# A change to a kernel

A Trainium2 kernel in Tile. Each change is traced through the code before it is run; then its result is given, and at the end why.

## The inputs

From the reference program:

~~~python
D_MODEL = 4096
BATCH = 1
SEQ = 256
DEPTH = 1
HEAD_DIM = 64
MIX_WIDTH = D_MODEL
RWKV_WIDTH = 3 * D_MODEL // 8
FOX_WIDTH = 3 * D_MODEL // 8
MEM_WIDTH = D_MODEL // 4
RWKV_HEADS = RWKV_WIDTH // HEAD_DIM
FOX_HEADS = FOX_WIDTH // HEAD_DIM
MEM_HEADS = 4
MEM_HEAD_DIM = MEM_WIDTH // MEM_HEADS
N_MEM = 256
DECAY_LORA = 128
ICLR_LORA = 128
Q_BLOCK = 128
RMS_EPS = 1e-6
GN_EPS = 64e-5
RWKV_SHIFT_SPLITS = [RWKV_WIDTH, RWKV_WIDTH, RWKV_WIDTH, DECAY_LORA, ICLR_LORA]
RWKV_SHIFT_WIDTH = 3 * RWKV_WIDTH + DECAY_LORA + ICLR_LORA
REST_SPLITS = [RWKV_WIDTH, FOX_WIDTH, FOX_WIDTH, FOX_WIDTH, FOX_HEADS, FOX_WIDTH, MEM_WIDTH, MEM_WIDTH]
REST_WIDTH = RWKV_WIDTH + 4 * FOX_WIDTH + FOX_HEADS + 2 * MEM_WIDTH
IN_WIDTH = RWKV_SHIFT_WIDTH + REST_WIDTH
kernel_name = "hymba_rwkv7_fox_memxattn_layer"
_first_inputs = setup_inputs
_narrow_inputs = setup_inputs
~~~

The reference program's inputs, by name, type and shape:

~~~text
x: float32 [1, 256, 4096]
mem: float32 [1, 256, 4096]
g_pre: float32 [1, 4096]
w_in: float32 [1, 4096, 14616]
mu_rwkv: float32 [1, 4864]
w0: float32 [1, 1536]
w_decay_up: float32 [1, 128, 1536]
a0: float32 [1, 1536]
w_iclr_up: float32 [1, 128, 1536]
k_k: float32 [1, 1536]
k_a: float32 [1, 1536]
r_k: float32 [1, 24, 64]
ln_x_w: float32 [1, 1536]
ln_x_b: float32 [1, 1536]
b_f: float32 [1, 24]
g_mem: float32 [1, 4096]
w_mem_kv: float32 [1, 4096, 2048]
w_out: float32 [1, 4096, 4096]
g_post: float32 [1, 4096]
~~~

## The kernel

This version passes the check below.

~~~python
from contextlib import ExitStack
import numpy as np
import concourse.bass as bass
import concourse.tile as tile
from concourse import mybir
F32 = mybir.dt.float32
F32R = mybir.dt.float32r
AF = mybir.ActivationFunctionType
ALU = mybir.AluOpType
AX = mybir.AxisListType
PSUM = bass.MemoryType.PSUM
P = 128
T = 256
D = 4096
KT = D // P
HD = 64
NH = 24
NPAIR = NH // 2
WID = NH * HD
CH = 64
NCH = T // CH
RMS_EPS = 1e-6
GN_EPS = 64e-5
DECAY_C = float(np.exp(-0.5))
NEG = -3.0e38
O_R, O_K, O_V, O_WL, O_AL = 0, 1536, 3072, 4608, 4736
O_GR, O_FQ, O_FK, O_FV, O_FL, O_GF, O_MQ, O_GM = (
    4864, 6400, 7936, 9472, 11008, 11032, 12568, 13592)
def _tiles_order():
    t = [("mem", 128 * i) for i in range(8)]
    for h in range(4):
        t += [("in", O_MQ + 256 * h + 128 * j) for j in range(2)]
        t += [("in", O_GM + 256 * h + 128 * j) for j in range(2)]
    t += [("in", O_WL), ("in", O_AL)]
    for g in range(6):
        for o in (O_R, O_K, O_V, O_GR):
            t += [("in", o + 256 * g + 128 * j) for j in range(2)]
        for p in (2 * g, 2 * g + 1):
            t += [("in", o + 128 * p) for o in (O_FQ, O_FK, O_GF)]
    return t
W_TILES = _tiles_order()
W_INDEX = {k: i for i, k in enumerate(W_TILES)}
Y_ORDER = list(range(24, 32)) + list(range(0, 24))
C_ID, C_MASK, C_CAUS, C_BLK, C_TRI, C_X0, C_ONE, C_SEL, C_END = 0, 128, 256, 384, 512, 640, 896, 1024, 1048
def _constants():
    c = np.zeros((P, C_END), np.float32)
    i = np.arange(P)
    c[:, C_ID:C_ID + P] = np.eye(P)
    s, t = (i % CH)[:, None], np.arange(CH)[None, :]
    c[:, C_MASK:C_MASK + CH] = s < t
    c[:, C_MASK + CH:C_MASK + 2 * CH] = s <= t
    c[:, C_CAUS:C_CAUS + P] = np.where(i[None, :] <= i[:, None], 0.0, NEG)
    c[:, C_BLK:C_BLK + P] = (i[:, None] // HD) == (i[None, :] // HD)
    c[:, C_TRI:C_TRI + P] = i[:, None] <= i[None, :]
    dup = (i % 32) // 8
    x0 = np.zeros((P, 32, 8), np.float32)
    for d in range(4):
        for k in range(8):
            x0[dup == d, d * 8 + k, k] = 1.0
    c[:, C_X0:C_X0 + 256] = x0.reshape(P, 256)
    c[:, C_ONE:C_ONE + P] = 1.0
    for k in range(NH):
        c[k, C_SEL + k] = c[NH + k, C_SEL + k] = 1.0
    return c
_PCOLS = [("g_pre", 32), ("g_mem", 32), ("mu_rwkv", 38), ("w0", 12), ("a0", 12), ("k_k", 12),
          ("k_a", 12), ("r_k", 12), ("ln_x_w", 12), ("ln_x_b", 12)]
P_OFF = {}
_o = 0
for _n, _w in _PCOLS:
    P_OFF[_n] = _o
    _o += _w
P_END = _o
def pack(inputs):
    f = {k: np.ascontiguousarray(v) for k, v in inputs.items()}
    w_in = f["w_in"].reshape(D, -1)
    w_mem = f["w_mem_kv"].reshape(D, -1)
    w_out = f["w_out"].reshape(D, D)
    x = f["x"].reshape(T, D)
    mem = f["mem"].reshape(T, D)
    wT = np.empty((len(W_TILES), P, KT, P), np.float32)
    for i, (src, off) in enumerate(W_TILES):
        w = w_in if src == "in" else w_mem
        wT[i] = w[:, off:off + P].reshape(KT, P, P).transpose(1, 0, 2)
    wN = np.empty((2, P, KT, 512), np.float32)
    for i in range(2):
        wN[i] = w_mem[:, 1024 + 512 * i:1536 + 512 * i].reshape(KT, P, 512).transpose(1, 0, 2)
    wV = np.empty((6, P, KT, 256), np.float32)
    for i in range(6):
        wV[i] = w_in[:, O_FV + 256 * i:O_FV + 256 * i + 256].reshape(KT, P, 256).transpose(1, 0, 2)
    wO = np.empty((8, P, KT, 512), np.float32)
    wo = w_out.reshape(KT, P, D)[Y_ORDER]
    for i in range(8):
        wO[i] = wo[:, :, 512 * i:512 * i + 512].transpose(1, 0, 2)
    wL = np.ascontiguousarray(w_in[:, O_FL:O_FL + NH].reshape(KT, P, NH).transpose(1, 0, 2))
    lora = np.stack([f["w_decay_up"].reshape(P, 6, 256), f["w_iclr_up"].reshape(P, 6, 256)], axis=2)
    par = np.concatenate([f[n].reshape(w, P).T for n, w in _PCOLS], axis=1)
    return {
        "x": x, "mem": mem,
        "xT": np.ascontiguousarray(x.T.reshape(KT, P, T).transpose(1, 0, 2)),
        "memT": np.ascontiguousarray(mem.T.reshape(KT, P, T).transpose(1, 0, 2)),
        "wT": wT, "wN": wN, "wV": wV, "wO": wO, "wL": wL,
        "lora": np.ascontiguousarray(lora),
        "par": np.ascontiguousarray(par),
        "b_f": f["b_f"].reshape(1, NH),
        "g_post": f["g_post"].reshape(1, D),
        "cst": _constants(),
    }
def f32(ap):
    return ap.bitcast(F32)
class Layer:
    def __init__(self, tc, a, ctx, dbg=None):
        self.tc, self.nc, self.a, self.dbg = tc, tc.nc, a, dbg or {}
        pool = lambda **k: ctx.enter_context(tc.tile_pool(**k))
        self.cp = pool(name="cp", bufs=1)
        self.wp = pool(name="wp", bufs=3)
        self.p4 = pool(name="p4", bufs=16)
        dr = pool(name="dr", bufs=1, space=bass.MemoryType.DRAM)
        self.ydram = [dr.tile([P, 4, T], F32, name=f"yd{i}") for i in range(8)]
        self.ncum = dr.tile([NH, T], F32, name="ncum")
        self.pj = pool(name="pj", bufs=4, space=PSUM)
        self.bg = pool(name="bg", bufs=4, space=PSUM)
    def slot(self, name, dt=F32):
        return self.p4.tile([P, 4, T], dt, tag="p4", name=name)
    def psb(self, name):
        return self.bg.tile([P, 512], F32, tag="bg", name=name)
    def setup(self):
        nc, cp = self.nc, self.cp
        self.cst = cp.tile([P, C_END], F32, name="cst")
        self.par = cp.tile([P, P_END], F32, name="par")
        self.eps = cp.tile([P, 2], F32, name="eps")
        nc.vector.memset(self.eps[:, 0:1], RMS_EPS)
        nc.vector.memset(self.eps[:, 1:2], GN_EPS)
        self.ident = self.cst[:, C_ID:C_ID + P]
        self.blk = self.cst[:, C_BLK:C_BLK + P]
        self.ones = self.cst[:, C_ONE:C_ONE + P]
    def prm(self, name, i, rows=slice(0, P)):
        o = P_OFF[name] + i
        return self.par[rows, o:o + 1]
    def wsplit(self, src, shape, name):
        nc = self.nc
        raw = self.wp.tile(shape, F32, tag="raw", name=f"raw{name}", bufs=4)
        nc.sync.dma_start(raw, src)
        wh = self.wp.tile(shape, F32R, tag="wh", name=f"wh{name}")
        wl = self.wp.tile(shape, F32R, tag="wl", name=f"wl{name}")
        nc.scalar.activation(wh, raw, AF.Copy)
        nc.vector.tensor_tensor(wl, raw, f32(wh), ALU.subtract)
        return wh, wl
    def proj_t(self, key, xs, name):
        nc = self.nc
        i = W_INDEX[key]
        ps = self.pj.tile([P, 512], F32, tag="pj", name=f"pj{name}")
        o = ps[:, 0:T]
        for j in range(4):
            with self.tc.high_priority(offset=self.ahead):
                wh, wl = self.wsplit(self.a["wT"][i, :, 8 * j:8 * j + 8, :], [P, 8, P], f"{name}_{j}")
            for k in range(8):
                kt = 8 * j + k
                xh, xl = (s[kt // 4][:, kt % 4, :] for s in xs)
                nc.tensor.matmul(o, wh[:, k, :], xh, start=(kt == 0), stop=False)
                nc.tensor.matmul(o, wh[:, k, :], xl, start=False, stop=False)
                nc.tensor.matmul(o, wl[:, k, :], xh, start=False, stop=(kt == KT - 1))
        return o
    def proj_n(self, src, xs, name):
        nc = self.nc
        nco = src.shape[2]
        kc = 1024 // nco
        ps = [self.pj.tile([P, 512], F32, tag="pj", name=f"pn{name}_{t}")[:, 0:nco] for t in range(2)]
        for j in range(KT // kc):
            with self.tc.high_priority(offset=self.ahead):
                wh, wl = self.wsplit(src[:, kc * j:kc * j + kc, :], [P, kc, nco], f"n{name}_{j}")
            for k in range(kc):
                kt = kc * j + k
                for t in range(2):
                    xh, xl = (s[kt // 4][:, kt % 4, P * t:P * t + P] for s in xs)
                    nc.tensor.matmul(ps[t], xh, wh[:, k, :], start=(kt == 0), stop=False)
                    nc.tensor.matmul(ps[t], xh, wl[:, k, :], start=False, stop=False)
                    nc.tensor.matmul(ps[t], xl, wh[:, k, :], start=False, stop=(kt == KT - 1))
        return ps
    def rstd_of(self, src, pool, name):
        nc = self.nc
        ss = self.cp.tile([P, 2, 4], F32, name=f"ss{name}")
        for t in range(2):
            for q in range(4):
                st = pool.tile([P, 1024], F32, tag="xraw", name=f"nat{name}{t}{q}", bufs=3)
                nc.sync.dma_start(st, src[P * t:P * t + P, 1024 * q:1024 * q + 1024])
                nc.scalar.activation(st, st, AF.Square, accum_out=ss[:, t, q:q + 1])
        r = self.cp.tile([P, 2], F32, name=f"r{name}")
        nc.vector.tensor_reduce(r, ss, AX.X, ALU.add)
        nc.scalar.activation(r, r, AF.Sqrt, bias=self.eps[:, 0:1], scale=1.0 / D)
        nc.vector.reciprocal(r, r)
        dg = pool.tile([P, T], F32, tag="dg", name=f"dg{name}", bufs=1)
        for t in range(2):
            nc.vector.tensor_scalar(dg[:, P * t:P * t + P], self.ident, r[:, t:t + 1], None, ALU.mult)
        ps = self.psb(f"rb{name}")
        nc.tensor.matmul(ps[:, 0:T], self.ones, dg, start=True, stop=True)
        rb = pool.tile([P, T], F32, tag="rb", name=f"rb{name}", bufs=2)
        nc.scalar.activation(rb, ps[:, 0:T], AF.Copy)
        return r, rb
    def put_y(self, kt, y, g, pool):
        yt = pool.tile([P, T], F32, tag="yt", name=f"yt{kt}", bufs=2)
        self.nc.vector.tensor_tensor(yt, y, g, ALU.mult)
        self.nc.sync.dma_start(self.ydram[kt // 4][:, kt % 4, :], yt)
    def mem_phase(self):
        nc, tc, a = self.nc, self.tc, self.a
        with tc.tile_pool(name="pm", bufs=2) as pm:
            mh = [self.slot(f"mh{i}", F32R) for i in range(8)]
            ml = [pm.tile([P, 4, T], F32R, tag="ml", name=f"ml{i}", bufs=8) for i in range(8)]
            def split(i, src, g, h, l, rb):
                raw = pm.tile([P, 4, T], F32, tag="xraw", name=f"{g}raw{i}", bufs=3)
                nc.sync.dma_start(raw, src[:, 4 * i:4 * i + 4, :])
                for k in range(4):
                    sc = self.prm(g, 4 * i + k)
                    if rb is None:
                        nc.scalar.activation(h[:, k, :], raw[:, k, :], AF.Copy, scale=sc)
                        nc.vector.scalar_tensor_tensor(l[:, k, :], raw[:, k, :], sc, f32(h[:, k, :]),
                                                       ALU.mult, ALU.subtract)
                    else:
                        nc.vector.scalar_tensor_tensor(raw[:, k, :], raw[:, k, :], sc, rb,
                                                       ALU.mult, ALU.mult)
                        nc.scalar.activation(h[:, k, :], raw[:, k, :], AF.Copy)
                        nc.vector.tensor_tensor(l[:, k, :], raw[:, k, :], f32(h[:, k, :]), ALU.subtract)
            nc.sync.dma_start(self.par, a["par"])
            for i in range(8):
                split(i, a["memT"], "g_mem", mh[i], ml[i], None)
            nc.sync.dma_start(self.cst, a["cst"])
            ms = (mh, ml)
            rm, rmb = self.rstd_of(a["mem"], pm, "m")
            mk = [pm.tile([P, 4, T], F32, name=f"mk{i}", bufs=1) for i in range(2)]
            mv = [pm.tile([P, 4, T], F32, name=f"mv{i}", bufs=1) for i in range(2)]
            for i in range(2):
                ps = self.proj_n(a["wN"][i], ms, f"mv{i}")
                for t in range(2):
                    o = mv[t].rearrange("p a b -> p (a b)")[:, 512 * i:512 * i + 512]
                    nc.scalar.activation(o, ps[t], AF.Copy, scale=rm[:, t:t + 1])
            rx, rxb = self.rstd_of(a["x"], pm, "x")
            xh, xl = [], []
            self.xs = (xh, xl)
            def x_piece(i):
                xh.append(self.slot(f"xh{i}", F32R))
                xl.append(self.slot(f"xl{i}", F32R))
                split(i, a["xT"], "g_pre", xh[i], xl[i], rxb)
            for i in range(8):
                ps = self.proj_t(("mem", 128 * i), ms, f"mk{i}")
                nc.vector.tensor_tensor(mk[i // 4][:, i % 4, :], ps, rmb, ALU.mult)
                if i % 2 == 1:
                    x_piece(i // 2)
            for i in range(4, 8):
                x_piece(i)
            self.cum = self.forget_gates(pm)
            for h in range(4):
                q = pm.tile([P, 2, T], F32, tag="q", name=f"mq{h}", bufs=2)
                g = pm.tile([P, 2, T], F32, tag="g", name=f"mg{h}", bufs=2)
                for j in range(2):
                    ps = self.proj_t(("in", O_MQ + 256 * h + 128 * j), self.xs, f"mq{h}{j}")
                    nc.scalar.activation(q[:, j, :], ps, AF.Copy, scale=1.0 / 16.0)
                for j in range(2):
                    ps = self.proj_t(("in", O_GM + 256 * h + 128 * j), self.xs, f"gm{h}{j}")
                    nc.scalar.activation(g[:, j, :], ps, AF.Silu)
                sp = self.psb(f"ms{h}")
                sv = sp.rearrange("p (t m) -> p t m", t=2)
                for t in range(2):
                    for j in range(2):
                        c = 2 * h + j
                        nc.tensor.matmul(sv[:, t, :], q[:, j, P * t:P * t + P], mk[c // 4][:, c % 4, :],
                                         start=(j == 0), stop=(j == 1))
                nm = pm.tile([P, 2], F32, tag="nm", name=f"nm{h}")
                nc.vector.tensor_reduce(nm, sv, AX.X, ALU.max, negate=True)
                pr = pm.tile([P, 2, T], F32, tag="pr", name=f"pr{h}", bufs=1)
                sm = pm.tile([P, 2], F32, tag="sm", name=f"sm{h}")
                for t in range(2):
                    nc.scalar.activation(pr[:, t, :], sv[:, t, :], AF.Exp, bias=nm[:, t:t + 1],
                                         accum_out=sm[:, t:t + 1])
                nc.vector.reciprocal(sm, sm)
                for t in range(2):
                    nc.vector.tensor_scalar(pr[:, t, :], pr[:, t, :], sm[:, t:t + 1], None, ALU.mult)
                tp = self.psb(f"mt{h}")
                tv = tp.rearrange("p (m t) -> p m t", m=2)
                for t in range(2):
                    for m in range(2):
                        nc.tensor.transpose(tv[:, m, P * t:P * t + P], pr[:, t, P * m:P * m + P], self.ident)
                pt = pm.tile([P, 2, T], F32, tag="pt", name=f"pt{h}", bufs=1)
                nc.scalar.activation(pt, tv, AF.Copy)
                op = self.psb(f"mo{h}")
                ov = op.rearrange("p (d t) -> p d t", d=2)
                for d in range(2):
                    for m in range(2):
                        c = 256 * h + 128 * d
                        nc.tensor.matmul(ov[:, d, :], mv[m].rearrange("p a b -> p (a b)")[:, c:c + P],
                                         pt[:, m, :], start=(m == 0), stop=(m == 1))
                for d in range(2):
                    self.put_y(2 * h + d, ov[:, d, :], g[:, d, :], pm)
    def shift_mix(self, ps, mu, out, pr, name):
        nc = self.nc
        pt = pr.tile([P, T + 1], F32, tag="pt", name=f"pt{name}", bufs=2)
        nc.gpsimd.memset(pt[:, 0:1], 0.0)
        nc.scalar.activation(pt[:, 1:T + 1], ps, AF.Copy)
        df = pr.tile([P, T], F32, tag="e", name=f"df{name}", bufs=10)
        nc.vector.tensor_tensor(df, pt[:, 0:T], pt[:, 1:T + 1], ALU.subtract)
        nc.vector.scalar_tensor_tensor(out, df, self.prm("mu_rwkv", mu), pt[:, 1:T + 1], ALU.mult, ALU.add)
    def mix_phase(self):
        nc, tc, a = self.nc, self.tc, self.a
        EV, OD = slice(0, HD), slice(HD, P)
        with tc.tile_pool(name="pr", bufs=1) as pr:
            lr = []
            for n, off, mu in (("wl", O_WL, 36), ("al", O_AL, 37)):
                t = pr.tile([P, T], F32, tag="e", name=n, bufs=10)
                self.shift_mix(self.proj_t(("in", off), self.xs, n), mu, t, pr, n)
                if n == "wl":
                    nc.scalar.activation(t, t, AF.Tanh)
                h = pr.tile([P, T], F32R, name=f"{n}h")
                l = pr.tile([P, T], F32R, name=f"{n}l")
                nc.scalar.activation(h, t, AF.Copy)
                nc.vector.tensor_tensor(l, t, f32(h), ALU.subtract)
                lr.append((h, l))
            with tc.tile_pool(name="pf", bufs=1) as pf:
                for g in range(6):
                    self.rwkv_group(g, lr, pr)
                    self.fox_group(g, pf)
    def rwkv_group(self, g, lr, pr):
        nc, tc, a = self.nc, self.tc, self.a
        EV, OD = slice(0, HD), slice(HD, P)
        half = (EV, OD)
        N = f"r{g}"
        def e(name, shape=(P, T)):
            return pr.tile(list(shape), F32, tag="e", name=f"{name}{N}", bufs=10)
        def c4(ap):
            return ap.rearrange("p (c t) -> p c t", c=NCH)
        Tt = [pr.tile([P, 2, NCH, 2, CH], F32, name=f"T{e_}{N}", tag=f"T{e_}") for e_ in range(2)]
        NG = pr.tile([P, 2, NCH, 2, CH], F32, name=f"NG{N}", tag="NG")
        PC = pr.tile([P, 2, NCH], F32, name=f"PC{N}", tag="PC", bufs=2)
        BKn = pr.tile([P, NCH, 2, 2, HD], F32, name=f"BKn{N}", tag="BKn")
        gt = pr.tile([P, 2, T], F32, name=f"gt{N}", tag="gt")
        mask = self.cst[:, C_MASK:C_MASK + P].rearrange("p (u t) -> p u t", u=2)
        Vp, bv = [], []
        with tc.high_priority(offset=self.ahead):
            lh, ll = self.wsplit(a["lora"][:, g], [P, 2, 256], f"lo{N}")
        for p in range(2):
            kp = 2 * g + p
            n = f"{N}{p}"
            kps = self.proj_t(("in", O_K + 128 * kp), self.xs, f"k{n}")
            k = e(f"k{p}")
            self.shift_mix(kps, 12 + kp, k, pr, f"k{n}")
            sq = e(f"sq{p}")
            nc.scalar.activation(sq, k, AF.Square, scale=self.prm("k_k", kp))
            ss = self.psb(f"ss{n}")[:, 0:T]
            nc.tensor.matmul(ss, self.blk, sq, start=True, stop=True)
            rn = e(f"rn{p}")
            nc.vector.tensor_scalar(rn, ss, 1e-24, None, ALU.max)
            nc.scalar.activation(rn, rn, AF.Sqrt)
            nc.vector.reciprocal(rn, rn)
            kk = e(f"kk{p}")
            nc.vector.scalar_tensor_tensor(kk, k, self.prm("k_k", kp), rn, ALU.mult, ALU.mult)
            lps = self.psb(f"lp{n}")
            for u in range(2):
                o = lps[:, T * u:T * u + T]
                h, l = lr[u]
                cs = slice(128 * p, 128 * p + 128)
                nc.tensor.matmul(o, lh[:, u, cs], h, start=True, stop=False)
                nc.tensor.matmul(o, lh[:, u, cs], l, start=False, stop=False)
                nc.tensor.matmul(o, ll[:, u, cs], h, start=False, stop=True)
            La = pr.tile([P, NCH, 96], F32, name=f"La{n}", tag="La")
            Lb = pr.tile([P, NCH, 96], F32, name=f"Lb{n}", tag="Lb")
            nc.gpsimd.memset(La[:, :, 0:32], 0.0)
            nc.gpsimd.memset(Lb[:, :, 0:32], 0.0)
            nc.scalar.activation(La[:, :, 32:96], c4(lps[:, 0:T]), AF.Sigmoid, bias=self.prm("w0", kp))
            al = e(f"al{p}")
            nc.scalar.activation(al, lps[:, T:2 * T], AF.Sigmoid, bias=self.prm("a0", kp))
            s, d = La, Lb
            for i in range(6):
                w = 1 << i
                nc.vector.tensor_tensor(d[:, :, 32:96], s[:, :, 32:96], s[:, :, 32 - w:96 - w], ALU.add)
                s, d = d, s
            Pw = pr.tile([P, NCH, CH + 1], F32, name=f"Pw{n}", tag="Pw", bufs=2)
            Pi = e(f"Pi{p}")
            nc.scalar.activation(Pw, s[:, :, 31:96], AF.Exp, scale=-DECAY_C)
            nc.scalar.activation(c4(Pi), s[:, :, 32:96], AF.Exp, scale=DECAY_C)
            nc.gpsimd.tensor_copy(PC[:, p, :], Pw[:, :, CH])
            for u, hf in enumerate(half):
                nc.vector.scalar_tensor_tensor(Tt[u][hf, p, :, 0, :], c4(kk)[hf], -1.0, Pw[hf, :, 0:CH],
                                               ALU.mult, ALU.mult)
            BK = pr.tile([P, NCH, 3, CH], F32, name=f"BK{n}", tag="BK", bufs=2)
            nc.vector.tensor_tensor(kk, kk, al, ALU.mult)
            nc.vector.tensor_tensor(BK[:, :, 1, :], c4(kk), c4(Pi), ALU.mult)
            nc.vector.tensor_scalar(al, al, -1.0, self.prm("k_a", kp), ALU.add, ALU.mult)
            km = e(f"km{p}")
            nc.vector.scalar_tensor_tensor(km, al, 1.0, k, ALU.add, ALU.mult)
            nc.vector.tensor_tensor(BK[EV, :, 2, :], c4(km)[EV], c4(Pi)[EV], ALU.mult)
            nc.vector.tensor_tensor(BK[OD, :, 0, :], c4(km)[OD], c4(Pi)[OD], ALU.mult)
            rps = self.proj_t(("in", O_R + 128 * kp), self.xs, f"r{n}")
            r = e(f"r{p}")
            self.shift_mix(rps, kp, r, pr, f"r{n}")
            for u, hf in enumerate(half):
                nc.vector.tensor_tensor(Tt[u][hf, p, :, 1, :], c4(r)[hf], Pw[hf, :, 1:CH + 1], ALU.mult)
            nc.vector.scalar_tensor_tensor(r, r, self.prm("r_k", kp), km, ALU.mult, ALU.mult)
            for u, hf in enumerate(half):
                sl = slice(1, 3) if u == 0 else slice(0, 2)
                gp = self.psb(f"gp{n}{u}").rearrange("p (c k t) -> p c k t", c=NCH, k=2)
                for c in range(NCH):
                    nc.tensor.matmul(gp[:, c], BK[hf, c, sl, :], Tt[u][hf, p, c], start=True, stop=True)
                of = half[1 - u]
                mb = lambda rows: mask[rows].unsqueeze(1).to_broadcast([HD, NCH, 2, CH])
                nc.vector.tensor_tensor(NG[hf, p], gp[hf], mb(hf), ALU.mult)
                nc.vector.tensor_tensor(Tt[u][of, p], gp[of], mb(of), ALU.mult)
            for u, hf in enumerate(half):
                sl = slice(1, 3) if u == 0 else slice(0, 2)
                bt = self.psb(f"bt{n}{u}")[:, 0:T].rearrange("p (c j) -> p c j", c=NCH)
                for c in range(NCH):
                    nc.tensor.transpose(bt[:, c], BK[hf, c, sl, :], self.ident[hf, hf])
                nc.scalar.activation(BKn[:, :, p, u, :], bt, AF.Copy)
            vps = self.proj_t(("in", O_V + 128 * kp), self.xs, f"v{n}")
            vp = pr.tile([P, T + 2 * CH], F32, name=f"vp{n}", tag="vp", bufs=3)
            nc.gpsimd.memset(vp[:, 0:CH], 0.0)
            nc.gpsimd.memset(vp[:, CH + T:], 0.0)
            v = vp[:, CH:CH + T]
            self.shift_mix(vps, 24 + kp, v, pr, f"v{n}")
            Vp.append(vp)
            bs = self.psb(f"bs{n}")[:, 0:T]
            nc.tensor.matmul(bs, self.blk, r, start=True, stop=True)
            b = pr.tile([P, T], F32, name=f"bv{n}", tag="bv", bufs=3)
            nc.vector.tensor_tensor(b, bs, v, ALU.mult)
            bv.append(b)
        for p in range(2):
            gps = self.proj_t(("in", O_GR + 128 * (2 * g + p)), self.xs, f"g{N}{p}")
            nc.scalar.activation(gt[:, p, :], gps, AF.Silu)
        ng = NG.rearrange("p a c k t -> p (a c) k t")
        for q in (32, 96):
            nc.vector.tensor_copy(ng[q:q + 32, :, 0, 0:32], ng[q:q + 32, :, 0, 32:64])
        NN = pr.tile([P, 32, 32], F32, name=f"NN{N}", tag="NN")
        src = ng[:, :, 0, 0:32].rearrange("p u t -> p t u").unsqueeze(2).to_broadcast([P, 32, 4, 8])
        nc.vector.transpose(NN, src)
        nc.vector.memset(NN.rearrange("p t s -> p (t s)")[:, ::33], 1.0)
        X = pr.tile([P, 32, 8], F32, name=f"X{N}", tag="X")
        nc.gpsimd.tensor_copy(X, self.cst[:, C_X0:C_X0 + 256].rearrange("p (i c) -> p i c", c=8))
        xt = X.rearrange("p i c -> p c i")
        for i in range(1, 32):
            tm = pr.tile([P, 8, 32], F32, name=f"tm{N}{i}", tag="tm")
            nc.vector.tensor_tensor(tm[:, :, 0:i + 1], NN[:, i, 0:i + 1].unsqueeze(1).to_broadcast([P, 8, i + 1]),
                                    xt[:, :, 0:i + 1], ALU.mult)
            nc.vector.tensor_reduce(X[:, i, :], tm[:, :, 0:i + 1], AX.X, ALU.add)
        En = pr.tile([P, 8, 32], F32, name=f"En{N}", tag="En")
        nc.vector.transpose(En.rearrange("p u (d c) -> p c d u", d=4), xt)
        Et = pr.tile([P, 8, CH], F32, name=f"Et{N}", tag="Et")
        for q in range(4):
            rows = slice(32 * q, 32 * q + 32)
            o = 32 * (q % 2)
            nc.vector.transpose(Et[rows, :, o:o + 32], En[rows])
            if q % 2:
                nc.gpsimd.memset(Et[rows, :, 0:32], 0.0)
        zp = self.psb(f"zp{N}")[:, 0:256].rearrange("p (u c) -> p u c", u=8)
        for u in range(8):
            for o in (0, 64):
                nc.tensor.matmul(zp[o + 32:o + 64, u, :], ng[o:o + 32, u, 0, 32:64], En[o:o + 32, u, :],
                                 start=True, stop=True)
        Z = pr.tile([P, 8, 32], F32, name=f"Z{N}", tag="Z")
        for o in (32, 96):
            nc.scalar.activation(Z[o:o + 32], zp[o:o + 32], AF.Copy)
        ep = self.psb(f"ep{N}")[:, 0:256].rearrange("p (u c) -> p u c", u=8)
        for u in range(8):
            for o in (0, 64):
                nc.tensor.matmul(ep[o:o + 32, u, :], Z[o + 32:o + 64, u, :], Et[o + 32:o + 64, u, 32:64],
                                 start=True, stop=True)
        for o in (0, 64):
            nc.scalar.activation(Et[o:o + 32, :, 32:64], ep[o:o + 32], AF.Copy)
        Y = pr.tile([P, 2, T], F32, name=f"Y{N}", tag="Y")
        S = pr.tile([P, 2, HD], F32, name=f"S{N}_0", tag="S", bufs=2)
        nc.gpsimd.memset(S, 0.0)
        SU = pr.tile([P, 2, 2, 2, HD], F32, name=f"SU{N}_0", tag="SU", bufs=2)
        for u, hf in enumerate(half):
            nc.gpsimd.memset(SU[hf, :, u, 0, :], 0.0)
        for c in range(NCH):
            for u, hf in enumerate(half):
                of = half[1 - u]
                tv = self.psb(f"tv{N}{c}{u}")[:, 0:P].rearrange("p (a i) -> p a i", a=2)
                for p in range(2):
                    o = CH * (c + u)
                    nc.tensor.transpose(tv[:, p], Vp[p][hf, o:o + P], self.ident[hf, hf])
                nc.scalar.activation(SU[of, :, u, :, :], tv[of].unsqueeze(2).to_broadcast([HD, 2, 2, HD]), AF.Copy)
            rp = self.psb(f"rp{N}{c}")[:, 0:P].rearrange("p (a i) -> p a i", a=2)
            for p in range(2):
                for u, hf in enumerate(half):
                    nc.tensor.matmul(rp[hf, p, :], Tt[u][:, p, c, 0, :], SU[:, p, u, 0, :], start=True, stop=True)
            R = pr.tile([P, 2, HD], F32, name=f"R{N}{c}", tag="R", bufs=2)
            nc.vector.tensor_copy(R, rp)
            up = self.psb(f"up{N}{c}")[:, 0:P].rearrange("p (a i) -> p a i", a=2)
            for p in range(2):
                for u, hf in enumerate(half):
                    nc.tensor.matmul(up[hf, p, :], Et[hf, 4 * p + c, :], R[hf, p, :], start=True, stop=True)
            nc.vector.tensor_copy(SU[EV, :, 0, 1, :], up[EV])
            nc.scalar.activation(SU[OD, :, 1, 1, :], up[OD], AF.Copy)
            if c < NCH - 1:
                sp = self.psb(f"sp{N}{c}")[:, 0:P].rearrange("p (a i) -> p a i", a=2)
                for p in range(2):
                    for u, hf in enumerate(half):
                        nc.tensor.matmul(sp[hf, p, :], BKn[:, c, p, u, :], SU[:, p, u, 1, :], start=True, stop=True)
                nc.vector.tensor_tensor(S, S, sp, ALU.add)
                Sn = pr.tile([P, 2, HD], F32, name=f"S{N}_{c + 1}", tag="S", bufs=2)
                SUn = pr.tile([P, 2, 2, 2, HD], F32, name=f"SU{N}_{c + 1}", tag="SU", bufs=2)
                nc.vector.tensor_tensor(Sn, S, PC[:, :, c:c + 1].to_broadcast([P, 2, HD]), ALU.mult)
                for u, hf in enumerate(half):
                    nc.scalar.activation(SUn[hf, :, u, 0, :], Sn[hf], AF.Copy)
            yp = self.psb(f"yp{N}{c}")[:, 0:P].rearrange("p (a t) -> p a t", a=2)
            for p in range(2):
                for u, hf in enumerate(half):
                    nc.tensor.matmul(yp[hf, p, :], SU[:, p, u, 0, :], Tt[u][:, p, c, 1, :], start=True, stop=False)
                    nc.tensor.matmul(yp[hf, p, :], SU[hf, p, u, 1, :], NG[hf, p, c, 1, :], start=False, stop=True)
            nc.scalar.activation(Y[:, :, CH * c:CH * c + CH], yp, AF.Copy)
            if c < NCH - 1:
                S, SU = Sn, SUn
        for p in range(2):
            kp = 2 * g + p
            n = f"{N}{p}"
            mp = self.psb(f"mp{n}")[:, 0:T]
            nc.tensor.matmul(mp, self.blk, Y[:, p, :], start=True, stop=True)
            yc = e(f"yc{p}")
            nc.vector.scalar_tensor_tensor(yc, mp, -1.0 / HD, Y[:, p, :], ALU.mult, ALU.add)
            sq = e(f"ysq{p}")
            nc.scalar.activation(sq, yc, AF.Square)
            vp = self.psb(f"vv{n}")[:, 0:T]
            nc.tensor.matmul(vp, self.blk, sq, start=True, stop=True)
            sd = e(f"sd{p}")
            nc.scalar.activation(sd, vp, AF.Sqrt, bias=self.eps[:, 1:2], scale=1.0 / HD)
            nc.vector.reciprocal(sd, sd)
            nc.vector.tensor_tensor(yc, yc, sd, ALU.mult)
            nc.vector.tensor_scalar(yc, yc, self.prm("ln_x_w", kp), self.prm("ln_x_b", kp), ALU.mult, ALU.add)
            nc.vector.tensor_tensor(yc, yc, bv[p], ALU.add)
            self.put_y(8 + kp, yc, gt[:, p, :], pr)
    def forget_gates(self, pf):
        nc, a = self.nc, self.a
        with self.tc.high_priority(offset=self.ahead):
            raw = self.wp.tile([P, KT, NH], F32, tag="raw", name="rawfl", bufs=4)
            nc.sync.dma_start(raw, a["wL"])
            w = pf.tile([P, KT, 2, NH], F32R, name="wfl")
            nc.scalar.activation(w[:, :, 0, :], raw, AF.Copy)
            nc.vector.tensor_tensor(w[:, :, 1, :], raw, f32(w[:, :, 0, :]), ALU.subtract)
        bf = pf.tile([P, NH], F32, name="bf")
        nc.sync.dma_start(bf, a["b_f"].to_broadcast([P, NH]))
        ps = self.pj.tile([P, 512], F32, tag="pj", name="pjfl")[0:2 * NH, 0:T]
        for k in range(KT):
            xh, xl = (s[k // 4][:, k % 4, :] for s in self.xs)
            lw = w[:, k].rearrange("p a h -> p (a h)")
            nc.tensor.matmul(ps, lw, xh, start=(k == 0), stop=False)
            nc.tensor.matmul(ps, lw, xl, start=False, stop=(k == KT - 1))
        zz = pf.tile([2 * NH, T], F32, name="zz")
        nc.scalar.activation(zz, ps, AF.Copy)
        zp = self.psb("zfl")[:, 0:2 * NH].rearrange("p (t h) -> p t h", t=2)
        for t in range(2):
            nc.tensor.matmul(zp[:, t, :], zz[:, P * t:P * t + P], self.cst[0:2 * NH, C_SEL:C_SEL + NH],
                             start=True, stop=True)
        def sm(name):
            return pf.tile([P, 2, NH], F32, name=f"fl{name}")
        z, az, u, ln, t1, lf = (sm(n) for n in ("z", "az", "u", "ln", "t1", "lf"))
        nc.vector.tensor_tensor(z, zp, bf.unsqueeze(1).to_broadcast([P, 2, NH]), ALU.add)
        nc.vector.scalar_tensor_tensor(az, z, -1.0, z, ALU.mult, ALU.max)
        nc.scalar.activation(az, az, AF.Exp, scale=-1.0)
        nc.vector.tensor_scalar(u, az, 1.0, None, ALU.add)
        nc.scalar.activation(ln, u, AF.Ln)
        nc.vector.tensor_scalar(t1, u, -1.0, None, ALU.add)
        nc.vector.tensor_tensor(t1, az, t1, ALU.subtract)
        nc.vector.reciprocal(u, u)
        nc.vector.tensor_tensor(t1, t1, u, ALU.mult)
        nc.vector.tensor_tensor(ln, ln, t1, ALU.add)
        nc.vector.scalar_tensor_tensor(lf, z, 0.0, ln, ALU.min, ALU.subtract)
        tri = self.cst[:, C_TRI:C_TRI + P]
        cp = self.psb("cum")[:, 0:2 * NH].rearrange("p (t h) -> p t h", t=2)
        nc.tensor.matmul(cp[:, 0, :], tri, lf[:, 0, :], start=True, stop=True)
        nc.tensor.matmul(cp[:, 1, :], self.ones, lf[:, 0, :], start=True, stop=False)
        nc.tensor.matmul(cp[:, 1, :], tri, lf[:, 1, :], start=False, stop=True)
        cum = self.cp.tile([P, 2, NH], F32, name="cum")
        nc.vector.tensor_copy(cum, cp)
        tp = self.psb("cumt")[0:NH, 0:T]
        for t in range(2):
            nc.tensor.transpose(tp[:, P * t:P * t + P], cum[:, t, :], self.ident)
        nt = pf.tile([NH, T], F32, name="ncum")
        nc.scalar.activation(nt, tp, AF.Copy, scale=-1.0)
        nc.sync.dma_start(self.ncum, nt)
        return cum
    def fox_group(self, g, pf):
        nc, a, cum = self.nc, self.a, self.cum
        caus = self.cst[:, C_CAUS:C_CAUS + P]
        vn = pf.tile([P, 2, 256], F32, tag="vn", name=f"vn{g}", bufs=2)
        ps = self.proj_n(a["wV"][g], self.xs, f"fv{g}")
        for t in range(2):
            nc.scalar.activation(vn[:, t, :], ps[t], AF.Copy)
        for kp in (2 * g, 2 * g + 1):
            n = f"f{kp}"
            nq = pf.tile([P, 2, T], F32, tag="nq", name=f"nq{n}", bufs=2)
            nc.sync.dma_start(nq, self.ncum[2 * kp:2 * kp + 2, :].unsqueeze(0).to_broadcast([P, 2, T]))
            qk = []
            for off, sc in ((O_FQ, 0.125), (O_FK, 1.0)):
                ps = self.proj_t(("in", off + P * kp), self.xs, f"q{off}{n}")
                t = pf.tile([P, T], F32, tag=f"q{off}", name=f"q{off}{n}", bufs=2)
                nc.scalar.activation(t, ps, AF.Copy, scale=sc)
                qk.append(t)
            q, k = qk
            gt = pf.tile([P, T], F32, tag="gt", name=f"g{n}", bufs=2)
            nc.scalar.activation(gt, self.proj_t(("in", O_GF + P * kp), self.xs, f"g{n}"), AF.Silu)
            L = pf.tile([P, 2, 3, P], F32, tag="L", name=f"L{n}", bufs=2)
            Lf = L.rearrange("p u b s -> p u (b s)")
            for u in range(2):
                hf = slice(HD * u, HD * u + HD)
                h = 2 * kp + u
                sp = self.psb(f"s{n}{u}")[:, 0:384]
                nc.tensor.matmul(sp[:, 0:P], q[hf, 0:P], k[hf, 0:P], start=True, stop=True)
                nc.tensor.matmul(sp[:, P:384], q[hf, P:T], k[hf, :], start=True, stop=True)
                nc.vector.scalar_tensor_tensor(Lf[:, u, 0:P], sp[:, 0:P], cum[:, 0, h:h + 1], nq[:, u, 0:P],
                                               ALU.add, ALU.add)
                nc.vector.scalar_tensor_tensor(Lf[:, u, P:384], sp[:, P:384], cum[:, 1, h:h + 1], nq[:, u, :],
                                               ALU.add, ALU.add)
            dg = L[:, :, ::2, :]
            nc.vector.tensor_tensor(dg, dg, caus.unsqueeze(1).unsqueeze(1).to_broadcast([P, 2, 2, P]), ALU.add)
            mx = pf.tile([P, 2, 2], F32, tag="mx", name=f"mx{n}", bufs=2)
            sm = pf.tile([P, 2, 2], F32, tag="sm", name=f"sm{n}", bufs=2)
            spans = (slice(0, P), slice(P, 384))
            for t, sl in enumerate(spans):
                nc.vector.tensor_reduce(mx[:, t, :], Lf[:, :, sl], AX.X, ALU.max, negate=True)
            for u in range(2):
                for t, sl in enumerate(spans):
                    nc.scalar.activation(Lf[:, u, sl], Lf[:, u, sl], AF.Exp, bias=mx[:, t, u:u + 1],
                                         accum_out=sm[:, t, u:u + 1])
            nc.vector.reciprocal(sm, sm)
            op = self.psb(f"o{n}")[:, 0:T]
            for u in range(2):
                hf = slice(HD * u, HD * u + HD)
                for t, sl in enumerate(spans):
                    nc.vector.tensor_scalar(Lf[:, u, sl], Lf[:, u, sl], sm[:, t, u:u + 1], None, ALU.mult)
                tp = self.psb(f"t{n}{u}")[:, 0:384]
                for b in range(3):
                    nc.tensor.transpose(tp[:, P * b:P * b + P], L[:, u, b, :], self.ident)
                pt = pf.tile([P, 384], F32, tag="pt", name=f"pt{n}{u}", bufs=2)
                nc.scalar.activation(pt, tp, AF.Copy)
                c = 128 * (kp % 2) + HD * u
                nc.tensor.matmul(op[hf, :], vn[:, 0, c:c + HD], pt[:, 0:T], start=True, stop=False)
                nc.tensor.matmul(op[hf, P:T], vn[:, 1, c:c + HD], pt[:, T:384], start=False, stop=True)
            self.put_y(20 + kp, op, gt, pf)
    def split_y(self):
        nc = self.nc
        self.yh, self.yl = [], []
        for i in range(8):
            y = self.wp.tile([P, 4, T], F32, tag="raw", name=f"y{i}", bufs=4)
            nc.sync.dma_start(y, self.ydram[i])
            h, l = self.slot(f"yh{i}", F32R), self.slot(f"yl{i}", F32R)
            for k in range(4):
                nc.scalar.activation(h[:, k, :], y[:, k, :], AF.Copy)
                nc.vector.tensor_tensor(l[:, k, :], y[:, k, :], f32(h[:, k, :]), ALU.subtract)
            self.yh.append(h)
            self.yl.append(l)
    def out_phase(self):
        nc, tc, a = self.nc, self.tc, self.a
        with tc.tile_pool(name="po", bufs=2) as po:
            yg, ss = [], po.tile([P, 2, 8], F32, name="oss", bufs=1)
            xr = [po.tile([P, 2, 512], F32, tag="xr", name=f"xr{i}", bufs=8) for i in range(8)]
            for i in range(8):
                gp = po.tile([P, 512], F32, tag="gp", name=f"gp{i}")
                nc.sync.dma_start(gp, a["g_post"][:, 512 * i:512 * i + 512].to_broadcast([P, 512]))
                ps = self.proj_n(a["wO"][i], (self.yh, self.yl), f"o{i}")
                nc.sync.dma_start(xr[i], a["x"].rearrange("(t p) d -> p t d", p=P)[:, :, 512 * i:512 * i + 512])
                yt = po.tile([P, 2, 512], F32, tag="yg", name=f"yg{i}", bufs=8)
                yg.append(yt)
                for t in range(2):
                    sq = po.tile([P, 512], F32, tag="sq", name=f"sq{i}{t}", bufs=1)
                    nc.scalar.activation(sq, ps[t], AF.Square, accum_out=ss[:, t, i:i + 1])
                    nc.vector.tensor_tensor(yt[:, t, :], ps[t], gp, ALU.mult)
            r = po.tile([P, 2], F32, name="orr", bufs=1)
            nc.vector.tensor_reduce(r, ss, AX.X, ALU.add)
            nc.scalar.activation(r, r, AF.Sqrt, bias=self.eps[:, 0:1], scale=1.0 / D)
            nc.vector.reciprocal(r, r)
            out = a["out"].rearrange("(t p) d -> p t d", p=P)
            for i in range(8):
                for t in range(2):
                    nc.vector.scalar_tensor_tensor(xr[i][:, t, :], yg[i][:, t, :], r[:, t:t + 1],
                                                   xr[i][:, t, :], ALU.mult, ALU.add)
                nc.sync.dma_start(out[:, :, 512 * i:512 * i + 512], xr[i])
def hybrid_layer(tc, a, parts="mrfo", dbg=None):
    with ExitStack() as ctx:
        l = Layer(tc, a, ctx, dbg)
        l.ahead = 2000
        l.setup()
        l.mem_phase()
        l.mix_phase()
        l.split_y()
        if "d" in parts:
            for i, (h, lo) in enumerate(zip(l.yh, l.yl)):
                tc.nc.sync.dma_start(a["dy"][0, i], f32(h).rearrange("p a b -> p (a b)"))
                tc.nc.sync.dma_start(a["dy"][1, i], f32(lo).rearrange("p a b -> p (a b)"))
        if "o" in parts:
            l.out_phase()
_INS = ["x", "mem", "xT", "memT", "wT", "wN", "wV", "wO", "wL", "lora", "par", "b_f", "g_post", "cst"]
def kernel(**inputs):
    import concourse.bacc as bacc
    from concourse.bass_utils import run_bass_kernel_spmd
    nc = bacc.Bacc("TRN2", target_bir_lowering=False, num_devices=1)
    packed = pack({k: np.asarray(v) for k, v in inputs.items()})
    arrays, a = {}, {}
    for n in _INS:
        arrays[f"in_{n}"] = packed[n]
        a[n] = nc.dram_tensor(f"in_{n}", packed[n].shape, F32, kind="ExternalInput").ap()
    a["out"] = nc.dram_tensor("out_0", (T, D), F32, kind="ExternalOutput").ap()
    with tile.TileContext(nc, schedule_with_timeline_sim=True) as tc:
        hybrid_layer(tc, a)
    r = run_bass_kernel_spmd(nc, [arrays], core_ids=[0])
    return r.results[0]["out_0"].reshape(1, T, D)
~~~

## The check

Each version is built for the chip and then run in the instruction-level simulator with its race detector on. The run must end, and the outputs must be finite and agree with the reference within bounds. A version can fail by a data race, a semaphore race, a deadlock, NaN or inf, wrong values, a read of memory that it has not written, or a refusal by the build. The simulator fills memory that was never written with NaN and refuses most reads of bytes that still belong to an earlier tile. Tile gives a tile its slot at its first write; tiles of one tag take their slots in the order in which the code first writes them, while other ready work may be reordered; a deadlock over slots is found when the kernel is built.

## Change 1, to the kernel above

~~~diff
--- before.py
+++ after.py
@@ -160,12 +160,14 @@
                 nc.tensor.matmul(o, wh[:, k, :], xl, start=False, stop=False)
                 nc.tensor.matmul(o, wl[:, k, :], xh, start=False, stop=(kt == KT - 1))
         return o
-    def proj_n(self, src, xs, name):
+    def proj_n(self, src, xs, name, pre=None):
         nc = self.nc
         nco = src.shape[2]
         kc = 1024 // nco
         ps = [self.pj.tile([P, 512], F32, tag="pj", name=f"pn{name}_{t}")[:, 0:nco] for t in range(2)]
         for j in range(KT // kc):
+            if pre:
+                pre(kc * j)
             with self.tc.high_priority(offset=self.ahead):
                 wh, wl = self.wsplit(src[:, kc * j:kc * j + kc, :], [P, kc, nco], f"n{name}_{j}")
             for k in range(kc):
@@ -219,16 +221,19 @@
                                                        ALU.mult, ALU.mult)
                         nc.scalar.activation(h[:, k, :], raw[:, k, :], AF.Copy)
                         nc.vector.tensor_tensor(l[:, k, :], raw[:, k, :], f32(h[:, k, :]), ALU.subtract)
+            ms = (mh, ml)
             nc.sync.dma_start(self.par, a["par"])
-            for i in range(8):
-                split(i, a["memT"], "g_mem", mh[i], ml[i], None)
-            nc.sync.dma_start(self.cst, a["cst"])
-            ms = (mh, ml)
-            rm, rmb = self.rstd_of(a["mem"], pm, "m")
             mk = [pm.tile([P, 4, T], F32, name=f"mk{i}", bufs=1) for i in range(2)]
             mv = [pm.tile([P, 4, T], F32, name=f"mv{i}", bufs=1) for i in range(2)]
+            ahead, self.ahead = self.ahead, 0
             for i in range(2):
-                ps = self.proj_n(a["wN"][i], ms, f"mv{i}")
+                pre = (lambda kt: kt % 4 == 0 and split(kt // 4, a["memT"], "g_mem", mh[kt // 4], ml[kt // 4], None)
+                       ) if i == 0 else None
+                ps = self.proj_n(a["wN"][i], ms, f"mv{i}", pre)
+                if i == 0:
+                    nc.sync.dma_start(self.cst, a["cst"])
+                    rm, rmb = self.rstd_of(a["mem"], pm, "m")
+                    self.ahead = ahead
                 for t in range(2):
                     o = mv[t].rearrange("p a b -> p (a b)")[:, 512 * i:512 * i + 512]
                     nc.scalar.activation(o, ps[t], AF.Copy, scale=rm[:, t:t + 1])
@@ -316,6 +321,7 @@
                 for g in range(6):
                     self.rwkv_group(g, lr, pr)
                     self.fox_group(g, pf)
+                self.split_y(pf)
     def rwkv_group(self, g, lr, pr):
         nc, tc, a = self.nc, self.tc, self.a
         EV, OD = slice(0, HD), slice(HD, P)
@@ -631,17 +637,30 @@
                 c = 128 * (kp % 2) + HD * u
                 nc.tensor.matmul(op[hf, :], vn[:, 0, c:c + HD], pt[:, 0:T], start=True, stop=False)
                 nc.tensor.matmul(op[hf, P:T], vn[:, 1, c:c + HD], pt[:, T:384], start=False, stop=True)
-            self.put_y(20 + kp, op, gt, pf)
-    def split_y(self):
+            if kp < NPAIR - 1:
+                self.put_y(20 + kp, op, gt, pf)
+            else:
+                self.last = (op, gt)
+    def split_y(self, pool):
         nc = self.nc
         self.yh, self.yl = [], []
         for i in range(8):
-            y = self.wp.tile([P, 4, T], F32, tag="raw", name=f"y{i}", bufs=4)
-            nc.sync.dma_start(y, self.ydram[i])
+            n = 3 if i == 7 else 4
+            if n == 4:
+                y = self.slot(f"y{i}")
+            else:
+                y = pool.tile([P, 2, 3, P], F32, tag="L", name=f"y{i}", bufs=2)
+                y = y.rearrange("p u b s -> p (u b s)").rearrange("p (k t) -> p k t", t=T)
+            nc.sync.dma_start(y, self.ydram[i][:, 0:n, :])
             h, l = self.slot(f"yh{i}", F32R), self.slot(f"yl{i}", F32R)
             for k in range(4):
-                nc.scalar.activation(h[:, k, :], y[:, k, :], AF.Copy)
-                nc.vector.tensor_tensor(l[:, k, :], y[:, k, :], f32(h[:, k, :]), ALU.subtract)
+                if k < n:
+                    yk = y[:, k, :]
+                else:
+                    yk = pool.tile([P, T], F32, tag="yt", name="ytlast", bufs=2)
+                    nc.vector.tensor_tensor(yk, *self.last, ALU.mult)
+                nc.scalar.activation(h[:, k, :], yk, AF.Copy)
+                nc.vector.tensor_tensor(l[:, k, :], yk, f32(h[:, k, :]), ALU.subtract)
             self.yh.append(h)
             self.yl.append(l)
     def out_phase(self):
@@ -677,7 +696,6 @@
         l.setup()
         l.mem_phase()
         l.mix_phase()
-        l.split_y()
         if "d" in parts:
             for i, (h, lo) in enumerate(zip(l.yh, l.yl)):
                 tc.nc.sync.dma_start(a["dy"][0, i], f32(h).rearrange("p a b -> p (a b)"))
~~~

### Trace

1. Hunks in order.
 - `proj_n` gains `pre=None`, called as `pre(kc * j)` before each weight chunk.
 - `mem_phase`: `ms` moves up. The eight `memT` splits move inside the first `proj_n` through `pre`. The `cst` DMA and `rstd_of(a["mem"], ...)` move after that `proj_n`. `self.ahead` is 0 during it and is then restored. Tags: `xraw` (3), `ml` (8), `p4` (16), `raw` (4), `pj` (4 banks).
 - `mix_phase` calls `self.split_y(pf)` while `pf` is open.
 - `fox_group`: pair 11 stores `self.last = (op, gt)` instead of calling `put_y`.
 - `split_y`: y0 to y6 move from tag `raw` to `p4`. y7 uses `pf` tag `L` with three rows, and its fourth row comes from `self.last` through tag `yt`.
 - `hybrid_layer` drops its own `split_y` call.

2. Is each `mh[i]`, `ml[i]` written before its matmul? `wN[0]` has shape [P, 32, 512], so `nco` = 512, `kc` = 2 and j runs 0..15. At j=0, `pre(0)` runs `split(0, ...)`, and matmuls kt 0,1 read piece 0. At j=1, `pre(2)` is false on `kt % 4 == 0`, and kt 2,3 read piece 0. At j=8, `pre(16)` splits piece 4 for kt 16,17. At j=14, `pre(28)` splits piece 7, and j=15 reads it for kt 30,31. All eight pieces are written, each ahead of its readers. The lambda uses only its own `kt` and names bound earlier, and it is None for i=1.

3. Does anything read `par` or `cst` too early? `split` with `rb` None reads `self.prm("g_mem", ...)`, and the `par` DMA stands before the loop. The first `cst` reader is `rstd_of`, through `self.ident` and `self.ones`; the line `nc.sync.dma_start(self.cst, a["cst"])` stands directly before it. `self.eps` is memset in `setup`. `rm` and `rmb` are bound at i=0 before the evacuation that reads `rm[:, t:t + 1]`, and `rmb` is next used for mk0. All written first.

4. Can the first `proj_n` jam on slots? It holds two `pj` banks until `rm` exists. `rm` needs eight `nat` tiles in `xraw`. These follow the mraw tiles, each of which is freed once its ACT and VectorE split has read it. No `nat` tile waits on `pj`. The i=1 group takes the other two banks, and mk0 waits for the first evacuation. A `raw` chunk is freed by its own two split operations, while `wh` and `wl` are freed by matmuls that need only an earlier split. The wait chain runs forward only. With `offset=self.ahead` equal to 0 the weight work should keep its plain priority; the body of `high_priority` is not printed, so its treatment of 0 is unseen. `self.ahead = ahead` comes before the i=1 call.

5. Is a bank or accumulation group disturbed by the interleaving? The splits write SBUF only. Each of the two groups owns a whole [P, 512] bank and opens with `start=(kt == 0)`. `rstd_of` writes its sum matrix into a `bg` bank, a different tile. The Trainium skill's PSUM page says a first matmul's clear covers its own 2 KiB bank only, so neither group can clear the other.

6. `p4` in `split_y`: do 23 new tiles fit 16 slots? Before it, mh0-7 are dead after mk7, and all 16 slots hold xh and xl until pair 11's `O_GF` projection, which precedes `split_y` in code. First-write order is y0, yh0, yl0, y1, ..., y6, yh6, yl6, yh7, yl7. At y5 the count is 16: five each of yh and yl, plus y0..y5. yh5 then needs a release, and y0 supplies one after yl0's four subtracts. Those need only yh0 and yl0, already placed. At the end 14 yh/yl tiles plus y6 occupy 15 slots; yh7 takes the sixteenth and yl7 takes y6's slot after yl6 is finished. The live set peaks at 16.
 Would a strict rotation break this? Index 17 (yl5) would then wait on index 1 (yh0), live until `out_phase`. But slots come from a free pool, so any released y serves. Closed on that allocation rule.

7. Is the y7 tile shaped correctly? [P, 2, 3, P] is 768 fp32 elements per partition; flattened and cut with t=256 it gives k=3. The source `self.ydram[7][:, 0:3, :]` is [P, 3, 256]. Tag `L` has two slots with this very shape, so y7 waits only for pair 10's `L`, whose transposes come before. Loop k=0..2 reads rows 0..2, and row 3 is never indexed because `k < n` fails there.

8. Is any unwritten DRAM row read? Rows 0..7 come from the memory heads (`2 * h + d`), 8..19 from `put_y(8 + kp, ...)`, and 20..30 from pairs 0..10. Row 31 lies at `ydram[7][:, 3, :]` and is neither written nor read. Product 31 lands in `h[:, 3, :]` of piece 7, the same place as before, so `Y_ORDER` still fits. Writes and reads of each `ydram` tile meet on the same tracked tile.

9. Does `self.last` survive? `op` is a slice of a `bg` tile, and after pair 11 no code calls `psb`; `out_phase` uses only `pj`. `gt` is the newest of two `gt` slots. `nc.vector.tensor_tensor(yk, *self.last, ALU.mult)` expands to (out, op, gt, mult): one PSUM input and one SBUF input starting at partition 0. The PSUM page permits at most one PSUM tensor for VectorE, so this is legal. `yk` is a [P, T] tile of `yt` in `pf`, same shape and two slots as `put_y` uses. ACT and VectorE then read it into h and l.

10. Pool lifetime: `split_y(pf)` sits inside both `with` blocks, so `L`, `yt` and `gt` are live. yh and yl are in `p4`, which lasts for the whole kernel, so `out_phase` may read them. No tag grows: y left `raw`, whose weight tiles have the same 4 KiB row. The `raw` order is now weight tiles only, so early output weights cannot queue behind a y.

11. Forecast. No fault was found. The riskiest new access is the mix of short-lived y and long-lived yh/yl tiles in `p4`; it closes on `y = self.slot(f"y{i}")` being limited to seven tiles, with y7 taken from tag `L`, so the peak is exactly 16. A smaller doubt is `high_priority` with offset 0, whose body is unseen. The expected result is a pass with the same values.

Verdict before the run: it passes the check (chance of passing: 87 in 100).

### Result

The version passed the check.

## Why change 1 passed

A near version deadlocked:

~~~text
DeadlockException: Deadlock detected!
Tile gp2_20786 (needed by I-20787, InstDMACopy from kernel.py::668) is waiting for a slot of tag 'gp' of pool 'po' (bufs=2); all of that tag's slots are held by gp0_20186, gp1_20486.
Tile yl7_20161 (needed by I-20171, InstTensorTensor from kernel.py::658) is waiting for a slot of tag 'p4' of pool 'p4' (bufs=16); all of that tag's slots are held by y7_20158, yh0_20076, yh1_20088, yh2_20100, yh3_20112, yh4_20124, yh5_20136, yh6_20148, yh7_20160, yl0_20077, yl1_20089, yl2_20101, yl3_20113, yl4_20125, yl5_20137, yl6_20149.
[cut]
~~~

From that version to this one:

~~~diff
--- before.py
+++ after.py
@@ -647,10 +647,15 @@
         for i in range(8):
             n = 3 if i == 7 else 4
-            y = self.slot(f"y{i}")
-            nc.sync.dma_start(y[:, 0:n, :], self.ydram[i][:, 0:n, :])
+            if n == 4:
+                y = self.slot(f"y{i}")
+            else:
+                y = pool.tile([P, 2, 3, P], F32, tag="L", name=f"y{i}", bufs=2)
+                y = y.rearrange("p u b s -> p (u b s)").rearrange("p (k t) -> p k t", t=T)
+            nc.sync.dma_start(y, self.ydram[i][:, 0:n, :])
             h, l = self.slot(f"yh{i}", F32R), self.slot(f"yl{i}", F32R)
             for k in range(4):
-                yk = y[:, k, :]
-                if k >= n:
+                if k < n:
+                    yk = y[:, k, :]
+                else:
                     yk = pool.tile([P, T], F32, tag="yt", name="ytlast", bufs=2)
                     nc.vector.tensor_tensor(yk, *self.last, ALU.mult)
~~~

The riskiest place is the end of `split_y`, on tag `p4` with 16 slots. The rule comes from the code and the message: a tile keeps its slot until its last access, read or write, is done. All eight `yh` and eight `yl` tiles stay live into `out_phase`, which needs exactly 16 slots, so no y tile may hold one while `yl7` is first written.

In the near version y7 also came from `self.slot(f"y{i}")`. The message lists y7, `yh0` to `yh7` and `yl0` to `yl6`: 1 + 8 + 7 = 16 holders, with `yl7` waiting. y7 is read by the operations that write `yl7`, so it could not be released first. The `gp2` wait likely follows: `gp0` and `gp1` are read only with finished output projections, and those need `yl7`.

This version takes y7 from `pool.tile([P, 2, 3, P], F32, tag="L", ...)`. At piece 7, `p4` then holds 14 `yh`/`yl` tiles and at most y6 besides. `yh7` takes the sixteenth slot, and `yl7` takes y6's slot once piece 6 is split. Three rows suffice, since row 3 of piece 7 comes from `self.last`. The deadlock was found at build; the simulator pass says nothing about a chip run.

The trace in hindsight. The forecast was right. Step 6 decided it, and its counts recompute: 7 + 16 = 23 new tiles, 16 held at y5, and `yl7` taking y6's slot. Step 11 named the limit that the near version lacked: only seven y tiles from `self.slot(f"y{i}")`, with y7 taken from tag `L`. Step 10 has a false phrase: "whose weight tiles have the same 4 KiB row". The lora tile [P, 2, 256] has 2,048 bytes per partition and `rawfl` [P, 32, 24] has 3,072; only the projection chunks have 4,096, which still sets the slot size. Step 4 rested partly on the unprinted body of `high_priority`; the pass settles that offset 0 neither stops the build nor deadlocks here. The pass also fits step 6's free-pool reading over strict rotation.

To carry over. When staging tiles share a tag with results that stay live, count the holders at the last result's first write: its own staging source still occupies a slot, so long-lived results that fill the whole tag leave that last source no room.
